# A change to a kernel

A Trainium2 kernel in raw Bass. Each change is traced through the code before it is run; then its result is given, and at the end why.

## The inputs

From the reference program:

~~~python
D_MODEL = 1024
BATCH = 1
SEQ = 1024
DEPTH = 2
DEC_BATCH = 8
DEC_SEQ = 1
PAST_LEN = 2048
PAGE_SIZE = 128
N_EVEN = (DEPTH + 1) // 2
N_ODD = DEPTH // 2
HA = 4
DA = D_MODEL // (4 * HA)
DVA = 2 * DA
HB = 4
DKB = D_MODEL // (2 * HB)
DVB = D_MODEL // (2 * HB)
C_QKV_B = 2 * HB * DKB + HB * DVB
GDN_CONV = 4
GDN_CHUNK = 64
D_CONV = D_MODEL
CONV_W = 31
D_FF = -(-8 * D_MODEL // (3 * 256)) * 256
NUM_BUCKETS = 32
MAX_DISTANCE = 128
QBLOCK = 128
RMS_EPS = 1e-6
LN_EPS = 1e-5
IN_SIZES = (HA * 2 * DA, HA * 2 * DA, HA * DVA, C_QKV_B, HB * DVB, HB, HB)
IN_COLS = sum(IN_SIZES)
IN_SPLITS = tuple(int(s) for s in np.cumsum(IN_SIZES)[:-1])
MIX_OUT = HA * DVA + HB * DVB
kernel_name = 'hybrid_diffattn_gdn_conformer_step'
~~~

The reference program's inputs, by name, type and shape:

~~~text
x_prompt: float32 [1, 1024, 1024]
x_sample: float32 [8, 1, 1024]
cache_attn_k: float32 [1, 160, 128, 4, 128]
cache_attn_v: float32 [1, 160, 128, 4, 128]
page_table: int32 [8, 16]
state_gdn_conv: float32 [1, 8, 3, 1536]
state_gdn_s: float32 [1, 8, 4, 128, 128]
state_conv_buf: float32 [1, 8, 30, 1024]
norm_mix: float32 [2, 1024]
norm_ffn: float32 [2, 1024]
norm_final: float32 [1024]
w_in: float32 [1, 1024, 3592]
w_out: float32 [1, 1024, 1024]
gdn_conv_w: float32 [1, 4, 1536]
gdn_A_log: float32 [1, 4]
gdn_dt_bias: float32 [1, 4]
gdn_norm_w: float32 [1, 128]
lam_q1: float32 [1, 64]
lam_k1: float32 [1, 64]
lam_q2: float32 [1, 64]
lam_k2: float32 [1, 64]
diff_subln_w: float32 [1, 128]
rel_bias: float32 [32, 4]
conv_w_pw1: float32 [1, 1024, 2048]
conv_b_pw1: float32 [1, 2048]
conv_w_dw: float32 [1, 31, 1024]
conv_b_dw: float32 [1, 1024]
conv_ln_g: float32 [1, 1024]
conv_ln_b: float32 [1, 1024]
conv_w_pw2: float32 [1, 1024, 1024]
conv_b_pw2: float32 [1, 1024]
ffn_w_gate: float32 [2, 1024, 2816]
ffn_w_up: float32 [2, 1024, 2816]
ffn_w_down: float32 [2, 2816, 1024]
~~~

## The kernel

This version passes the check below. Parts that the changes do not touch are left out, as marked.

~~~python
import math
from contextlib import ExitStack
import numpy as np
import concourse.bass as bass
from concourse import mybir
F32, I32, U8, F32R = mybir.dt.float32, mybir.dt.int32, mybir.dt.uint8, mybir.dt.float32r
ALU = mybir.AluOpType
ACT = mybir.ActivationFunctionType
AX = mybir.AxisListType
ds = bass.ds
P = 128
D = 1024
KD = D // P
# ... lines 14 to 16 left out
TT = T + B
NCH = 3
CH = TT // NCH
# ... lines 20 to 35 left out
V_MIX0, V_MIX1, V_FFN0, V_FFN1, V_FIN, V_BA, V_BG, V_BDW, V_LG, V_LB, V_BPW2, V_WDW = range(12)
# ... lines 37 to 66 left out
class Chain:
    def __init__(self, eng, sem):
        self.eng, self.sem, self.n, self.i, self.per = eng, sem, 0, None, 0
    def __call__(self, ins):
        ins.then_inc(self.sem, 1)
        self.n += 1
        self.eng.wait_ge(self.sem, self.n if self.i is None else self.i * self.per + self.n)
    def lagged(self, ins):
        ins.then_inc(self.sem, 1)
        self.n += 1
        self.eng.wait_ge(self.sem, self.n - 1 if self.i is None else self.i * self.per + (self.n - 1))
    def settle(self):
        self.eng.wait_ge(self.sem, self.n if self.i is None else self.i * self.per + self.n)
    def enter(self, i, per_round):
        self.i, self.per, self.start = i, per_round, self.n
    def leave(self, rounds):
        assert self.n - self.start == self.per, (self.n - self.start, self.per)
        self.n = self.start + rounds * self.per
        self.i = None
class Marks:
    def __init__(self, sem, **steps):
        self.sem, self.steps = sem, steps
    def wait(self, eng, name, n=1):
        before = list(self.steps)[:list(self.steps).index(name)]
        eng.wait_ge(self.sem, sum(self.steps[x] for x in before) + n)
class Gemm:
    def __init__(self, sems, rounds, last=(2, 5, 8, 11)):
        self.full, self.free = sems["full"], sems["free"]
        self.last = last
        self.per, self.rounds = last[3] + 1, rounds
        self.jobs0 = sems["jobs"]
        sems["jobs"] += self.per * rounds
    def grant(self, eng, parities):
        if self.jobs0 == 0:
            for p in parities:
                eng.sem_inc(self.free[p], 3)
    def wait_bank(self, pe, i, j):
        pe.wait_ge(self.free[j % 2], i * (self.per // 2) + (self.jobs0 // 2 + j // 2 + 1))
    def wait_full(self, eng, i, j):
        eng.wait_ge(self.full, i * self.per + (self.jobs0 + j + 1))
    def wait_read(self, eng, i, j):
        self.wait_pair(eng, i, j, j % 2)
    def wait_pair(self, eng, i, j, parity):
        eng.wait_ge(self.free[parity], i * (self.per // 2) + (self.jobs0 // 2 + j // 2 + 4))
    def wait_all_read(self, eng):
        for p in (0, 1):
            eng.wait_ge(self.free[p], 3 + (self.jobs0 + self.rounds * self.per) // 2)
def build(nc, a, o):
    with ExitStack() as ctx:
        def sb(name, shape, dt=F32):
            return ctx.enter_context(nc.sbuf_tensor(name, shape, dt))
        def sem(name):
            return ctx.enter_context(nc.semaphore(name))
        bank = ctx.enter_context(nc.psum_tensor("bank", [P, 8, 512], F32))
        place = {"res_a": -(-nc.sbuf_base // 32) * 32}
        res_a = sb("res_a", [P, KD, TT])
        res_b = sb("res_b", [P, KD, TT])
# ... lines 124 to 130 left out
        rstd = sb("rstd", [P, NCH, CH])
# ... lines 132 to 138 left out
        vec = sb("vec", [P, KD, NV])
        gcw = sb("gcw", [P, 12, GW])
        gst = sb("gst", [P, 12, B, GW - 1])
        sbias = sb("sbias", [P, 3, H])
        gate0 = sb("gate0", [P, 2, H])
        hw = sb("hw", [P, 2])
        lam = sb("lam", [P, 8])
        pages = sb("pages", [1, P], I32)
        place["aw"] = -(-nc.sbuf_base // 32) * 32
        aw = sb("aw", [P, B, PG, H])
        gnew = sb("gnew", [P, 12, GW - 1 + B])
        wba = sb("wba", [P, KD, 32])
        fold = sb("fold", [P, 2 * H])
        sq = sb("sq", [P, 12, B])
        probs = sb("probs", [P, B, PG, 2 * H])
        state = sb("state", [P, H, P])
        state_flat = state[:].rearrange("p h e -> p (h e)")
        small = sb("small", [P, 512])
        park = nc.dram_tensor("park", (P, KD * TT), F32, kind="Internal")
        vn_rows = nc.dram_tensor("vn_rows", (1, B * H * P), F32, kind="Internal")
        brow = nc.dram_tensor("brow", (P, H, 384), F32, kind="Internal")
        brow_one = nc.dram_tensor("brow_one", (1, H, 384), F32, kind="Internal")
        decay_rows_out = nc.dram_tensor("decay_rows", (NB * H, P), F32, kind="Internal")
        def tiles(n0, n):
            return big[:, n0 * TT:(n0 + n) * TT].rearrange("p (n t) -> p n t", n=n)
        def flat(off, *shape, parts=P):
            n = int(np.prod(shape))
            v = big[0:parts, off:off + n]
            names = "abc"[:len(shape)]
            if len(shape) == 1:
                return v
            return v.rearrange(f"p ({' '.join(names)}) -> p {' '.join(names)}", **{k: s for k, s in zip(names[1:], shape[1:])})
        def vcol(v, k):
            return vec[:, k, v:v + 1]
        xrows = flat(8192, NB, D)
        merge_words = flat(16384, 2 * LEVELS * P).bitcast(I32)
        ROWS = 16384 + 2 * LEVELS * P
        vrows = flat(ROWS, D, parts=NV)
        grows = flat(ROWS + D, CQ, parts=GW)
        srows = flat(ROWS + D + CQ, CQ, parts=B * (GW - 1))
        hot = flat(ROWS + D + 2 * CQ, 384, parts=NBUCKET)
        aw_room = aw[:].rearrange("p b g h -> p (b g h)")
        hots = aw_room[0:NBUCKET, 0:3 * P].rearrange("p (a m) -> p a m", a=3)
        rel = aw_room[0:NBUCKET, 384:384 + H]
        lamv = aw_room[0:DA, 392:396]
# ... lines 184 to 190 stand in the diff
        xt_act = sem("xt_act")
        xt_dve = sem("xt_dve")
        set_mm = sem("set_mm")
        lam_prod = sem("lam_prod")
        set_dve = sem("set_dve")
        lam_exp = sem("lam_exp")
        bias_io = sem("bias_io")
        dve_step, pool_step = sem("dve_step"), sem("pool_step")
        w_in = [sem(f"w_in{s}") for s in range(4)]
        w_rounds = [0, 0]
        n_sq, n_acc = sem("n_sq"), sem("n_acc")
        n_mm = sem("n_mm")
        n_log = sem("n_log")
        n_rstd = sem("n_rstd")
        n_out = sem("n_out")
        LN_EXP = "natural_log_exp_and_others"
        def chunk(c):
            return slice(c * CH, (c + 1) * CH)
        def norm_square(act, nn, c, m, x):
            q = 3 * nn + c
            if m == 0 and q:
                act.wait_ge(n_mm, q)
            elif m == 1 and q:
                act.wait_ge(n_acc, 3 * q)
            elif m >= 2:
                act.wait_ge(n_acc, 3 * q + m - 1)
            s = 2 * min(m, 1)
            act.activation(tmp[:, s:s + 2, :], x[:, 2 * m:2 * m + 2, chunk(c)], ACT.Square).then_inc(n_sq, 1)
        def norm_squares(act, nn, c, x, ready=None):
            for m in range(KD // 2):
                if ready:
                    ready(c, m)
                norm_square(act, nn, c, m, x)
        def norm_add_one(dve, nn, c, m):
            q = 3 * nn + c
            dve.wait_ge(n_sq, 4 * q + m + 1)
            if m >= 2:
                dve.wait_ge(n_acc, 3 * q + m - 1)
            dve.tensor_tensor(tmp[:, 0:2, :], tmp[:, 0:2, :], tmp[:, 2:4, :], ALU.add).then_inc(n_acc, 1)
        def norm_add(dve, nn, c):
            for m in range(1, KD // 2):
                norm_add_one(dve, nn, c, m)
        def norm_mm(pe, nn, c):
            q = 3 * nn + c
            pe.wait_ge(n_acc, 3 * q + 3)
# ... lines 236 to 240 left out
        def norm_root(act, nn, c, eps=1e-6, at=None):
            q = 3 * nn + c
            act.wait_ge(n_mm, q + 1)
            act.activation(rstd[:, c, :], bank[:, 6 + q % 2 if at is None else at, 0:CH], ACT.Ln, scale=1.0 / D, bias=eps).then_inc(n_log, 1)
            act.wait_ge(n_log, q + 1)
            act.activation(rstd[:, c, :], rstd[:, c, :], ACT.Exp, scale=-0.5).then_inc(n_rstd, 1)
        def norm_apply(dve, nn, c, x, out, wv, ks=range(KD)):
            dve.wait_ge(n_rstd, 3 * nn + c + 1)
            for k in ks:
                dve.scalar_tensor_tensor(out[:, k, chunk(c)], x[:, k, chunk(c)], vcol(wv, k), rstd[:, c, :],
                                         ALU.mult, ALU.mult).then_inc(n_out, 1)
        def load_slab(sp, g, i, s, source, before):
            if not isinstance(i, int):
                g.wait_full(sp, i, g.last[s] - g.per)
            elif i:
                g.wait_full(sp, i - 1, g.last[s])
            elif before is not None:
                before.wait_full(sp, before.rounds - 1, before.last[s])
            w = source(i, s)
            sp.dma_start(wring[:, s, 0:w.shape[1], :], w).then_inc(w_in[s], 16)
        def stream(sp, g, source, before, room={}):
            for s in range(4):
                if s in room:
                    room[s]()
                load_slab(sp, g, 0, s, source, before)
            with sp.Fori(1, g.rounds) as i:
                for s in range(4):
                    load_slab(sp, g, i, s, source, before)
        def job(pe, g, i, j, slots, rhs, ready=None):
            g.wait_bank(pe, i, j)
            total, k = sum(n for _, n in slots), 0
            for s, n in slots:
                for kk in range(n):
                    if ready:
                        ready(k)
                    mm = pe.matmul(bank[:, j % 6, 0:CH], wring[:, s, kk, :], rhs(k, j), start=(k == 0), stop=(k == total - 1))
                    k += 1
            mm.then_inc(g.full, 1)
            return mm
        def wait_slab(pe, i, s):
            pe.wait_ge(w_in[s], 16 * (i + w_rounds[1] + 1))
        def cols(w, n):
            return w.rearrange("(k p) n -> p k n", p=P)[:, :, ds(n * P, P)]
        g_sems = {"full": sem("job_full"), "free": [sem("bank_free_even"), sem("bank_free_odd")], "jobs": 0}
        g_att = Gemm(g_sems, 3)
        w_in0 = a["w_in"].rearrange("e k n -> (e k) n")
        blk = ctx.enter_context(nc.Block())
# ... lines 288 to 294 stand in the diff
            for n in range(3):
                rows(n)
            slab(0)
            for n in range(3, NB):
                rows(n)
            for n in range(1, 4):
                slab(n)
            lams = [a[k].rearrange("o (d u) -> (o d) u", u=1) for k in ("lam_q1", "lam_q2", "lam_k1", "lam_k2")]
            rest = [(grows, a["gdn_conv_w"].rearrange("o w d -> (o w) d")),
                    (srows, a["state_gdn_conv"].rearrange("o b w d -> (o b w) d")), (triu[:], a["c_triu"]), (causal[:], a["c_causal"]),
                    (merge_words, a["c_merge"]), (halves[:].rearrange("p a m -> p (a m)"), a["c_halves"]),
                    (hot, a["c_hot"]), (hots.rearrange("p a m -> p (a m)"), a["c_hots"]), (rel, a["rel_bias"]),
                    (pages[:], a["page_table"].rearrange("(o b) g -> o (b g)", o=1)),
                    (gate0[:, 0, :], a["gdn_A_log"].broadcast_to([P, H])), (gate0[:, 1, :], a["gdn_dt_bias"].broadcast_to([P, H])),
                    (hw[:, 0:1], a["diff_subln_w"].rearrange("o (d u) -> (o d) u", u=1)),
                    (hw[:, 1:2], a["gdn_norm_w"].rearrange("o (d u) -> (o d) u", u=1))]
            rest += [(lamv[:, q:q + 1], lams[q]) for q in range(4)]
            assert 16 * len(rest) == CONSTS
            for dst, src in rest:
                sp.dma_start(dst, src).then_inc(const_in, 16)
        CONSTS = 16 * 18
        VECS = 16 * 9
        def setup_act_loads(act):
            act.dma_start(vrows[V_MIX0:V_MIX0 + 2, :], a["norm_mix"]).then_inc(x_in[0], 16)
            act.dma_start(xsrows, a["x_sample"].rearrange("b o d -> (b o) d")).then_inc(vecs_in, 16)
            rows = [(a["norm_ffn"], V_FFN0, 2), (a["norm_final"].rearrange("(o d) -> o d", o=1), V_FIN, 1),
                    (a["conv_b_pw1"].rearrange("o (g d) -> (o g) d", g=2), V_BA, 2), (a["conv_b_dw"], V_BDW, 1),
                    (a["conv_ln_g"], V_LG, 1), (a["conv_ln_b"], V_LB, 1), (a["conv_b_pw2"], V_BPW2, 1),
                    (a["conv_w_dw"].rearrange("o w d -> (o w) d"), V_WDW, CW)]
            for src, r, m in rows:
# ... lines 325 to 332 stand in the diff
            for k in range(KD):
                mm = pe.transpose(bank[:, TURN[n] + k // 4, k % 4 * P:(k % 4 + 1) * P], xrows[:, n, k * P:(k + 1) * P], ident[:, :])
            mm.then_inc(xt_full, 1)
        def token_copy_act(act, n):
            act.wait_ge(xt_full, n + 1)
            act.activation(res_a[:, 0:4, n * P:(n + 1) * P], bank[:, TURN[n], :].rearrange("p (k t) -> p k t", k=4), ACT.Copy).then_inc(xt_act, 1)
        def token_copy_dve(dve, n):
            dve.wait_ge(xt_full, n + 1)
            dve.tensor_copy(res_a[:, 4:8, n * P:(n + 1) * P], bank[:, TURN[n] + 1, :].rearrange("p (k t) -> p k t", k=4)).then_inc(xt_dve, 1)
        def tokens_there(eng, n):
            eng.wait_ge(xt_act, n)
            eng.wait_ge(xt_dve, n)
        def att_dst(i, t, c):
# ... lines 346 to 352 stand in the diff
        x_parked = sem("x_parked")
        ATT_X, ATT_W = 12 * TT, 20 * TT
        att_xh = rounded("att_xh", "big", ATT_X, [P, KD, TT])
        att_xl = rounded("att_xl", "res_a", 0, [P, KD, TT])
        att_wh = [rounded(f"att_wh{u}", "big", ATT_W + u * D, [P, D]) for u in range(2)]
        att_wl = [rounded(f"att_wl{s}", "wring", s * SLAB * P, [P, D]) for s in range(4)]
        att_raw = [wring[:].rearrange("p s k n -> p s (k n)")[:, s, 0:D] for s in range(4)]
        wh_done, w_cut = sem("wh_done"), sem("w_cut")
        xh_done, x_cut = sem("xh_done"), sem("x_cut")
        ATT_UNITS = 8
        def att_cut_high(act, n):
            i, s = n // 4, n % 4
            act.wait_ge(w_in[s], 16 * (i + 1))
            if n >= 6:
                g_att.wait_full(act, (n - 2) // 4, g_att.last[(n - 2) % 4])
            act.activation(att_wh[n % 2][:, :], att_raw[s], ACT.Copy).then_inc(wh_done, 1)
        def att_cut_low(pool, n):
            pool.wait_ge(wh_done, n - 3)
            pool.tensor_tensor(att_wl[n % 4][:, :], att_raw[n % 4], att_wh[n % 2][:, :].bitcast(F32), ALU.subtract).then_inc(w_cut, 1)
        def att_tokens_high(act, c):
            act.activation(att_xh[:, :, chunk(c)], res_b[:, :, chunk(c)], ACT.Copy).then_inc(xh_done, 1)
        def att_tokens_low(dve, c):
            dve.wait_ge(xh_done, c + 1)
            dve.tensor_tensor(att_xl[:, :, chunk(c)], res_b[:, :, chunk(c)], att_xh[:, :, chunk(c)].bitcast(F32), ALU.subtract).then_inc(x_cut, 1)
        def pe_part1(pe):
            g = g_att
            def cut_job(n, c):
                i, s = n // 4, n % 4
                j = NCH * s + c
                if c == 0:
                    pe.wait_ge(w_cut, n - 3)
                if n == 4:
                    pe.wait_ge(x_cut, c + 1)
                g.wait_bank(pe, i, j)
                for k in range(KD):
                    wh_, wl_ = att_wh[n % 2][:, k * P:(k + 1) * P], att_wl[s][:, k * P:(k + 1) * P]
                    xh_, xl_ = att_xh[:, k, chunk(c)], att_xl[:, k, chunk(c)]
                    pe.matmul(bank[:, j % 6, 0:CH], wh_, xh_, start=(k == 0), stop=False)
                    pe.matmul(bank[:, j % 6, 0:CH], wh_, xl_, start=False, stop=False)
                    mm = pe.matmul(bank[:, j % 6, 0:CH], wl_, xh_, start=False, stop=(k == KD - 1))
                mm.then_inc(g.full, 1)
            def small_turns():
                pe.wait_ge(const_in, CONSTS)
                pe.wait_ge(n_log, 2)
                for k in range(12):
                    pe.transpose(bank[:, 7, k * GW:(k + 1) * GW], grows[:, k * P:(k + 1) * P], ident[0:GW, 0:GW])
                R = B * (GW - 1)
                for k in range(12):
                    mm = pe.transpose(bank[:, 7, 64 + k * R:64 + (k + 1) * R], srows[:, k * P:(k + 1) * P], ident[0:R, 0:R])
                mm.then_inc(set_mm, 1)
            def small_products():
                pe.wait_ge(n_log, 3)
                pe.wait_ge(lam_prod, 1)
                pe.wait_ge(ones_set, 1)
                for r in range(3):
                    pe.matmul(bank[:, 6, 448 + r * H:448 + (r + 1) * H], hots[:, r, :], rel, start=True, stop=True)
                pe.matmul(bank[:, 6, 480:482], ones[0:DA, :], lamp, start=True, stop=True)
                pe.matmul(bank[0:H, 6, 0:384], rel, hot, start=True, stop=True).then_inc(set_mm, 1)
            def vector_turns():
                pe.wait_ge(vecs_in, VECS)
                pe.wait_ge(xt_act, 6)
                pe.wait_ge(xt_dve, 6)
                for k in range(KD):
                    pe.transpose(bank[:, 7, k * NV:(k + 1) * NV], vrows[:, k * P:(k + 1) * P], ident[0:NV, 0:NV])
                for k in range(KD):
                    mm = pe.transpose(bank[:, 7, 448 + k * B:448 + (k + 1) * B], xsrows[:, k * P:(k + 1) * P], ident[0:B, 0:B])
                mm.then_inc(set_mm, 1)
            def round_job(c, s):
                if c == 0:
                    wait_slab(pe, 0, s)
                job(pe, g, 0, 4 * c + s, [(s, KD)], lambda k, j: res_b[:, k, chunk(j // 4)],
                    lambda k: pe.wait_ge(n_out, KD * c + k + 1) if s == 0 else None)
            for n in range(3):
                token_turn(pe, n)
            for k in range(KD):
# ... lines 428 to 436 stand in the diff
            token_turn(pe, 5)
            round_job(0, 1)
# ... lines 439 to 447 stand in the diff
            norm_mm(pe, 0, 2)
            round_job(1, 1)
            small_turns()
            round_job(1, 2)
            round_job(1, 3)
            small_products()
            for s in range(4):
                round_job(2, s)
            for n in range(4, 4 * g.rounds):
                for c in range(NCH):
                    cut_job(n, c)
            w_rounds[1] += g.rounds
        def act_part1(act):
            act.preload_act_table_set(LN_EXP)
            setup_act_loads(act)
            g_att.grant(act, [0])
            for n in range(3):
# ... lines 465 to 488 stand in the diff
            att_cut_high(act, 5)
            for n in range(4, 4 * g_att.rounds):
                for j in range(NCH * (n % 4), NCH * (n % 4 + 1)):
                    if j % 2 == 0:
                        copy_job(act, n // 4, j, j // NCH, j % NCH)
                if n + 2 < 4 * g_att.rounds:
                    att_cut_high(act, n + 2)
        def dve_part1(dve, step):
            dve.memset(ones[:], 1.0).then_inc(ones_set, 1)
            dve.memset(wba[:], 0.0).then_inc(ones_set, 1)
# ... lines 499 to 525 stand in the diff
                    dve.tensor_copy(merge[:].rearrange("p a l m -> p (a l m)"), merge_words)
                if j == 5:
                    dve.wait_ge(set_mm, 3)
                    dve.tensor_copy(gcw[:].rearrange("p k v -> p (k v)"), bank[:, 7, 0:12 * GW])
                    dve.tensor_copy(gst[:].rearrange("p k b w -> p (k b w)"), bank[:, 7, 64:64 + 12 * B * (GW - 1)])
                if j == 7:
                    dve.wait_ge(set_mm, 4)
                    dve.tensor_copy(sbias[:].rearrange("p r h -> p (r h)"), bank[:, 6, 448:448 + 3 * H])
                    dve.memset(bsb[:, 256:384], NEG)
                    dve.tensor_copy(bsb[:, 0:256], bank[0:H, 6, 0:256])
                    step(dve.tensor_copy(lam[:, 0:2], bank[:, 6, 480:482]))
                    dve.sem_inc(set_dve, 1)
                    dve.wait_ge(x_parked, 16)
                    for c in range(2):
                        att_tokens_low(dve, c)
                if j == 9:
                    att_tokens_low(dve, 2)
            dve.wait_ge(lam_exp, 1)
            step(dve.tensor_tensor(lam[:, 4:5], lam[:, 3:4], lam[:, 2:3], ALU.subtract))
            step(dve.tensor_scalar(lam[:, 5:6], lam[:, 4:5], LAM0, None, ALU.subtract))
            for i in range(1, g_att.rounds):
                for j in range(1, g_att.per, 2):
                    copy_job(dve, i, j, j // NCH, j % NCH)
        def z_slab(sp, n):
            if n < 2:
                g_att.wait_full(sp, g_att.rounds - 1, g_att.last[n])
            else:
                sp.wait_ge(z_full, NCH * (n - 1))
            sp.dma_start(wring[:, n % 2, 0:KD, :], cols(w_in0, 24 + n)).then_inc(z_in[n % 2], 16)
        def sp_part1(sp):
            setup_sp(sp)
            sp.wait_ge(n_out, NCH * KD)
            sp.dma_start(park.ap(), res_a[:].rearrange("p k t -> p (k t)")).then_inc(x_parked, 16)
            source = lambda i, s: cols(w_in0, i * 4 + s)
            for s in range(4):
                g_att.wait_full(sp, 0, 8 + s)
                sp.dma_start(wring[:, s, 0:KD, :], source(1, s)).then_inc(w_in[s], 16)
            for s in range(4):
                g_att.wait_full(sp, 1, g_att.last[s])
                sp.dma_start(wring[:, s, 0:KD, :], source(2, s)).then_inc(w_in[s], 16)
            sp.wait_ge(x_parked, 16)
            for n in range(2):
                z_slab(sp, n)
        def pool_part1(pool, step):
            pool.wait_ge(set_dve, 3)
            pool.dma_start(brow_one.ap().rearrange("q h m -> (q h) m"), bsb).then_inc(bias_io, 16)
# ... lines 572 to 574 left out
            for n in range(4, 4 * g_att.rounds):
# ... lines 576 to 583 left out
        vtok = res_a[:].rearrange("p k t -> p (k t)")[:, 4 * TT:4 * TT + NB * 512].rearrange("p (n e) -> p n e", n=NB)
        skv = flat(16480, 2, 512, parts=B)
        def kv_pe(pe):
            g_att.wait_all_read(pe)
# ... lines 588 to 625 left out
        mix = res_a
# ... lines 627 to 646 left out
        z_in, z_before, z_full, z_read = x_in[0:2], (48, 32), sem("z_full"), sem("z_read")
# ... lines 648 to 677 left out
        def att_pool(pool):
            g_att.wait_full(pool, g_att.rounds - 1, g_att.per - 1)
            pool.dma_start(biasT, bass.AP(tensor=brow, offset=P - 1, ap=[[H * 384 - 1, P], [384, H], [1, 256]])).then_inc(bias_io, 16)
        def att_pe(pe):
# ... lines 682 to 726 left out
            def z_products(f0, f1):
                for f in range(f0, f1):
# ... lines 729 to 734 left out
                    mm = pe.matmul(bank[:, 7, 0:CH], wring[:, n % 2, k, :], res_b[:, k, chunk(c)], start=(k == 0), stop=(k == KD - 1))
# ... lines 736 to 756 left out
        vflat = res_a[:].rearrange("p k t -> p (k t)")
# ... lines 758 to 825 left out
        def att_dve(dve, step):
# ... lines 827 to 858 left out
            def output_norm(h):
                dve.wait_ge(o_root, 2 * h + 2)
                dve.tensor_tensor(osb[h % 2], osb[h % 2], ssq.unsqueeze(2).to_broadcast([P, NB, P]), ALU.mult).then_inc(o_normed, 1)
# ... lines 862 to 902 left out
        l2_buf = [rstd[:].rearrange("p c t -> p (c t)")[:, 0:T], tmp[:].rearrange("p s c -> p (s c)")[:, 0:T]]
# ... lines 904 to 926 left out
        def gdn_in_sp(sp):
# ... lines 928 to 931 left out
            for s in range(4):
# ... lines 933 to 936 left out
                load_slab(sp, g_gdn, 0, s, lambda i, s: cols(w_in0, 12 + s), g_att)
# ... lines 938 to 941 left out
        def gdn_in_pe(pe):
# ... lines 943 to 947 left out
            for c in range(NCH):
                for k in range(KD):
                    q = k % 4
                    mm = pe.matmul(bank[32 * q:32 * (q + 1), (4, 5, 3)[c], 0:CH], wba[:, k, :], res_b[:, k, chunk(c)], start=(k < 4), stop=(k >= 4))
# ... lines 952 to 984 left out
            for J in range(g.per * g.rounds):
# ... lines 986 to 998 left out
                if J == g.per * g.rounds - 1:
# ... lines 1000 to 1003 left out
                pe.wait_ge(g.free[J % 2], g.jobs0 // 2 + J // 2 + (2 if J >= 4 else 1))
                for k in range(KD):
                    mm = pe.matmul(bank[:, J % 4, 0:CH], wring[:, n % 4, k, :], res_b[:, k, chunk(c)], start=(k == 0), stop=(k == KD - 1))
# ... lines 1007 to 1014 left out
        def gdn_in_act(act):
# ... lines 1016 to 1066 left out
            JOBS = g.per * g.rounds
            for J in range(JOBS):
# ... lines 1069 to 1075 left out
                act.activation(raw[:, n % 2, GW - 1 + c * CH:GW - 1 + (c + 1) * CH], bank[:, J % 4, 0:CH], ACT.Copy).then_inc(g.free[J % 2], 1)
# ... lines 1077 to 1111 left out
        def gdn_in_pool(pool):
# ... lines 1113 to 1115 left out
            def query(b):
                if b >= 2:
                    pool.wait_ge(qb_full, b - 1)
                pool.tensor_tensor(diagq[:, b % 2], ident[:].unsqueeze(1).to_broadcast([P, H, P]),
                                   sq[:, 0:H, b:b + 1].to_broadcast([P, H, P]), ALU.mult).then_inc(qb_diag, 1)
# ... lines 1121 to 1168 left out
        def gdn_in_dve(dve, step):
# ... lines 1170 to 1179 left out
            def score(p):
# ... lines 1181 to 1184 left out
                step.lagged(dve.tensor_tensor(ring[:, pp % 4], ring[:, pp % 4], bank[:, 6 + b % 2, :].unsqueeze(1).to_broadcast([P, 2, 512]), ALU.mult))
# ... lines 1186 to 1190 left out
            def gates_in():
                dve.wait_ge(ba_copied, NCH)
                dve.tensor_tensor(bad, ba[:, T:TT].unsqueeze(1).to_broadcast([P, 2 * H, B]),
                                  fold[:].unsqueeze(2).to_broadcast([P, 2 * H, B]), ALU.mult).then_inc(gate_marks.sem, 1)
            def gates_raw():
# ... lines 1196 to 1199 left out
                step(dve.tensor_tensor(ga, graw[:, :, H:2 * H], gate0[:, 1, :].unsqueeze(1).to_broadcast([P, NG, H]), ALU.add))
# ... lines 1201 to 1203 left out
                for m in range(2):
                    last = dve.scalar_tensor_tensor(ov[:, :, :, m], bank[:, 4, 448 + m * 32:448 + (m + 1) * 32].rearrange("p (h b) -> p b h", h=H), DA ** -0.5,
                                                    sbias[:, 2, :].unsqueeze(1).to_broadcast([P, B, H]), ALU.mult, ALU.add)
                last.then_inc(sm_dve_marks.sem, 1)
            def gates_out():
# ... lines 1209 to 1212 left out
                dve.scalar_tensor_tensor(gg, gsp, -1.0, decay_a.unsqueeze(1).to_broadcast([P, NG, H]), ALU.mult, ALU.mult).then_inc(gcol_marks.sem, 1)
# ... lines 1214 to 1223 left out
            def bias_pages():
                zv = zb.rearrange("p (g h m) -> p g h m", g=PG, h=H)
                for m in range(2):
                    dve.tensor_copy(zv[:, 0:PG - 1, :, m], sbias[:, 1, :].unsqueeze(1).to_broadcast([P, PG - 1, H]))
# ... lines 1228 to 1246 left out
            step(dve.scalar_tensor_tensor(pflat.rearrange("p (b x) -> p b x", b=B), pflat.rearrange("p (b x) -> p b x", b=B), DA ** -0.5,
                                          zb.unsqueeze(1).to_broadcast([P, B, PG * 2 * H]), ALU.mult, ALU.add))
# ... lines 1249 to 1275 left out
        def sm_subtract(dve, step):
            sm_pe_marks.wait(dve, "sm_bmax", 1)
            step(dve.tensor_copy(bmx, bank[:, 7, 320:320 + X]))
            mb = bmx.rearrange("p (b x) -> p b x", b=B).unsqueeze(2).to_broadcast([P, B, PG, 2 * H])
# ... lines 1280 to 1284 left out
        def sm_scale(dve, step):
# ... lines 1286 to 1291 left out
            step(dve.tensor_tensor(probs[:], probs[:], coef.rearrange("p (b x) -> p b x", b=B).unsqueeze(2).to_broadcast([P, B, PG, 2 * H]), ALU.mult))
# ... lines 1293 to 1296 left out
        def sample_taps(dve, step):
            dve.wait_ge(gnew_in, 12)
            e = tiles(0, 12)[:, :, T:TT]
            for q in range(GW):
                src = gst[:, :, :, q] if q < GW - 1 else gnew[:, :, GW - 1:GW - 1 + B]
                w = gcw[:, :, q:q + 1].to_broadcast([P, 12, B])
# ... lines 1303 to 1308 left out
        rb = res_b[:].rearrange("p k t -> p (k t)")
# ... lines 1310 to 1315 left out
        rstd_flat = rstd[:].rearrange("p c t -> p (c t)")
# ... lines 1317 to 1356 left out
        def chunk_sp(sp):
# ... lines 1358 to 1362 left out
            def slab(n):
                if n >= 4:
                    sp.wait_ge(w_in[n % 4], 16 * (g_att.rounds + g_gdn.rounds + 1))
# ... lines 1366 to 1398 left out
        def chunk_pool(pool):
            def identity(c):
                if c >= 2:
                    pool.wait_ge(x_full[c % 2], xs(c - 2, NL - 1))
                pool.tensor_copy(inv[c % 2], ident[:].unsqueeze(1).to_broadcast([P, H, P])).then_inc(inv_id, 1)
# ... lines 1404 to 1410 left out
            g_gdn.wait_full(pool, 0, g_gdn.rounds * g_gdn.per - 1)
# ... lines 1412 to 1491 left out
        x, xn = res_b, res_a
# ... lines 1493 to 1506 left out
        def x_back_sp(sp, c):
# ... lines 1508 to 1513 left out
            sp.dma_start(res_b[:, :, chunk(c)], src[:, :, chunk(c)]).then_inc(x_back, 16)
# ... lines 1515 to 1724 left out
        def chunk_act(act):
# ... lines 1726 to 1784 left out
            def outputs_out(c):
# ... lines 1786 to 1788 left out
                act.activation(res_a[:, H:2 * H, c * P:(c + 1) * P], b4(6), ACT.Copy).then_inc(oc_copied, 1)
# ... lines 1790 to 1838 left out
        def chunk_dve(dve, step):
# ... lines 1840 to 1870 left out
            def merge_into(out, src, lv, odd):
                m = merge[:, odd, lv, :].rearrange("p (n two s) -> p n two s", two=2, s=1 << lv)[:, :, odd, :]
                return dve.copy_predicated(halves_of(out, lv, odd), m.unsqueeze(1).to_broadcast([P, H, P >> (lv + 1), 1 << lv]), halves_of(src, lv, odd))
# ... lines 1874 to 1988 left out
        def out_read(eng, J):
            g_out.wait_read(eng, J // 12, J % 12)
        def out_pe(pe):
            def job_out(J):
# ... lines 1993 to 2002 left out
                pe.wait_ge(g_out.free[J % 2], g_out.jobs0 // 2 + J // 2 + (2 if J >= 4 else 1))
# ... lines 2004 to 2078 left out
        def out_act(act, f, cut):
# ... lines 2080 to 2114 left out
            norm_root(act, f.nn, 0)
            stream_high(act, f, 0)
            norm_squares(act, f.nn, 1, x, ready)
            norm_root(act, f.nn, 1)
# ... lines 2119 to 2123 left out
        def out_dve(dve, step):
            def add(J):
# ... lines 2126 to 2129 left out
                dve.tensor_tensor(d, d, bank[:, J % 4, 0:CH], ALU.add).then_inc(g_out.free[J % 2], 1)
# ... lines 2131 to 2190 left out
            norm_add(dve, f0.nn, 0)
# ... lines 2192 to 2221 left out
            norm_apply(dve, f0.nn, 0, x, x_scaled, V_FFN0)
            stream_low(dve, f0, 0)
            norm_add(dve, f0.nn, 1)
# ... lines 2225 to 2227 left out
            norm_apply(dve, f0.nn, 1, x, x_scaled, V_FFN0)
# ... lines 2229 to 2232 left out
            norm_add(dve, f0.nn, 2)
# ... lines 2234 to 2238 left out
        xh = rounded("xh", "res_a", 0, [P, KD, TT])
# ... lines 2240 to 2287 left out
        full, free = g_sems["full"], g_sems["free"]
        FIRST_JOB = g_sems["jobs"]
        def lin(i, per, c):
            if isinstance(i, tuple):
                return i[0] * (2 * per) + (per * i[1] + c)
            return i * per + c
# ... lines 2294 to 2305 left out
        def wait_job(eng, p, i, o):
            eng.wait_ge(full, lin(i, 12, off(p, i) + o + 1))
        def wait_job_read(eng, p, i, o):
            J = off(p, i) + o
            eng.wait_ge(free[J % 2], lin(i, 6, J // 2 + 4))
        def wait_reads_before(eng, p, i, o, parity):
            eng.wait_ge(free[parity], lin(i, 6, (off(p, i) + o) // 2 + 3))
        def wait_job_bank(pe, p, i, o):
            J = off(p, i) + o
            pe.wait_ge(free[J % 2], lin(i, 6, J // 2 + 2))
# ... lines 2316 to 2341 left out
        def sum_mm(pe, nn, c):
            q = nq(nn, c)
            pe.wait_ge(n_acc, 3 * q + 3)
            pe.wait_ge(n_out, KD * (q - 1))
# ... lines 2346 to 2348 left out
        def root(act, nn, c, eps=1e-6):
            q = nq(nn, c)
            act.wait_ge(n_mm, q + 1)
            act.activation(rstd[:, c, :], norm_bank(nn, c), ACT.Ln, scale=1.0 / D, bias=eps).then_inc(n_log, 1)
            act.wait_ge(n_log, q + 1)
            act.activation(norm_bank(nn, c), rstd[:, c, :], ACT.Exp, scale=-0.5).then_inc(n_rstd, 1)
        def apply(dve, nn, c, src, dst, wv, ks=range(KD)):
            dve.wait_ge(n_rstd, nq(nn, c) + 1)
            for k in ks:
                dve.scalar_tensor_tensor(dst[:, k, :], src[:, k, :], vcol(wv, k), norm_bank(nn, c), ALU.mult, ALU.mult).then_inc(n_out, 1)
# ... lines 2359 to 2361 left out
        def high_norm(act, kind, c, s, nn):
            for v in range(2):
                high(act, s, v, n_out, KD * nq(nn, c) + HK * (v + 1))
        def low(eng, kind, c, s, vs=(0, 1)):
            for v in vs:
                eng.wait_ge(xh_done, stream_count(kind, c) + v + 1)
                eng.wait_ge(x_cut, stream_count(kind, c) + v)
                eng.tensor_tensor(xl[:, HK * v:HK * (v + 1), chunk(s)], x_scaled[:, HK * v:HK * (v + 1), chunk(s)],
# ... lines 2370 to 2374 left out
        def late_sp(sp):
# ... lines 2376 to 2390 left out
            def body(p, i):
# ... lines 2392 to 2394 left out
                elif i:
# ... lines 2396 to 2449 left out
        def late_pe(pe):
# ... lines 2451 to 2473 left out
            def pw1(c):
                for x in range(2 * KD):
                    s, J = PW1_UNIT[c] + x, PW1_JOB[c] + x
                    pe.wait_ge(w_cut, ATT_UNITS + s + 1)
                    pe.wait_ge(free[J % 2], J // 2 + 2)
# ... lines 2479 to 2481 left out
            def pw2(c):
                for n in range(KD):
                    s, J = PW2_UNIT[c] + n, PW2_JOB[c] + n
                    pe.wait_ge(w_cut, ATT_UNITS + s + 1)
                    pe.wait_ge(free[J % 2], J // 2 + 2)
                    columns_job(pe, J, s, CONV_SLOT[c], halves_cut(pe, 2, c) if n == 0 else None)
            def history(u):
                pe.wait_ge(hist_in, 32)
                pe.wait_ge(n_out, KD * NCH * 2)
# ... lines 2491 to 2494 left out
            def mean(c):
                q = nq(3, c)
                pe.wait_ge(mean_summed, (KD - 1) * (c + 1))
                pe.wait_ge(n_out, KD * (q - 1))
# ... lines 2499 to 2502 left out
            def last_rows():
                pe.wait_ge(n_out, KD * (nq(4, 1) + 1))
                J = PW1_JOB[2] + 2 * KD - 1
                pe.wait_ge(free[J % 2], J // 2 + 4)
# ... lines 2507 to 2509 left out
            def rows_out(n):
                if n == 0:
                    pe.wait_ge(n_out, KD * (nq(5, 1) + 1))
# ... lines 2513 to 2515 left out
                for k in range(KD):
                    pe.wait_ge(n_out, KD * nq(5, (n * P + P - 1) // CH) + k + 1)
# ... lines 2518 to 2611 left out
        def late_act(act):
            def cut_at(s, per=0, i=0, where=None):
                act.wait_ge(raw_in[s % WQ], lin(i, per, 16 * (s // WQ + 1)))
# ... lines 2615 to 2617 left out
            def silu(p, i, t, o):
# ... lines 2619 to 2621 left out
                act.activation(gates_tmp[:, t, :], job_bank(off(p, i) + o), ACT.Silu).then_inc(free[0], 1)
# ... lines 2623 to 2645 left out
            def gate(c, n):
                J = PW1_JOB[c] + 2 * n
                act.wait_ge(full, J + 1)
                act.wait_ge(free[0], J // 2 + 3)
                act.wait_ge(free[1], J // 2 + (3 if n < 2 else 2))
                act.activation(gates_tmp[:, n % 2, :], job_bank(J), ACT.Sigmoid, bias=vcol(V_BG, n)).then_inc(free[0], 1)
# ... lines 2652 to 2663 left out
            def pw2(c):
# ... lines 2665 to 2667 left out
                act.wait_ge(free[(PW2_JOB[c] + KD - 1) % 2], (PW2_JOB[c] + KD - 1) // 2 + 4)
                act.wait_ge(free[(PW2_JOB[c] + KD - 2) % 2], (PW2_JOB[c] + KD - 2) // 2 + 4)
# ... lines 2670 to 2678 left out
            def swish(c):
                d = conv_columns(c)
                for k in range(KD):
                    act.wait_ge(n_out, KD * nq(3, c) + k + 1)
                    act.activation(d[:, k, :], d[:, k, :], ACT.Silu, bias=vcol(V_LB, k)).then_inc(ln_silu, 1)
# ... lines 2684 to 2829 left out
        def late_pool(pool):
# ... lines 2831 to 2846 left out
            def mean_sum(c, pairs):
                cs = x_scaled[:, :, chunk(CONV_SLOT[c])]
                for m in pairs:
                    pool.wait_ge(pair_conv, KD // 2 * c + m + 1)
                    for n in (2 * m, 2 * m + 1):
                        if n:
# ... lines 2853 to 2855 left out
                            elif c:
# ... lines 2857 to 2892 left out
        def late_dve(dve, step):
            acc = [bank[:, 4, :], bank[:, 5, :]]
            def hidden(p, i, t, o):
# ... lines 2896 to 2901 left out
                dve.tensor_tensor(hl[:, :], d, hh[:, :].bitcast(F32), ALU.subtract).then_inc(free[1], 1)
            def add(p, i, n, o=2):
# ... lines 2904 to 2907 left out
                dve.tensor_tensor(d, d, job_bank(J), ALU.add).then_inc(free[J % 2], 1)
# ... lines 2909 to 2924 left out
            def conv(count):
                for r in range(min(count, NTAPS - tap[1])):
# ... lines 2927 to 2932 left out
                    if q == 0:
                        step.lagged(dve.tensor_scalar(s, src, col, vcol(V_BDW, k), ALU.mult, ALU.add))
# ... lines 2935 to 2943 left out
            def glu_job(c, n):
                J = PW1_JOB[c] + 2 * n + 1
                dve.wait_ge(full, J + 1)
                dve.wait_ge(free[0], J // 2 + 4)
                dve.scalar_tensor_tensor(glu[:, n, HIST:GC], job_bank(J), vcol(V_BA, n), gates_tmp[:, n % 2, :], ALU.add, ALU.mult).then_inc(free[1], 1)
            def glu_read(n, c):
                J = PW1_JOB[c] + 2 * n + 1
                dve.wait_ge(free[1], J // 2 + 4)
            def pw1(c):
# ... lines 2953 to 2959 left out
                for n in range(KD):
# ... lines 2961 to 2963 left out
                    elif c and n == 3:
                        apply(dve, 4, c - 1, x[:, :, chunk(c - 1)], x_scaled[:, :, chunk(SLOT[c + 2])], V_FFN1)
                    elif n and n < KD - 1:
# ... lines 2967 to 2969 left out
                if c == 2:
# ... lines 2971 to 2973 left out
                    step(dve.tensor_tensor(cs, glu[:, :, HIST + TP:GC], vec[:, :, V_WDW + HIST].unsqueeze(2).to_broadcast([P, KD, B]), ALU.mult))
                    step(dve.tensor_tensor(cs, cs, ssum8, ALU.add))
                    step(dve.tensor_tensor(cs, cs, vec[:, :, V_BDW].unsqueeze(2).to_broadcast([P, KD, B]), ALU.add))
            def pw2(c):
                for n in range(KD):
# ... lines 2979 to 2981 left out
                    dve.scalar_tensor_tensor(d, job_bank(J), vcol(V_BPW2, n), d, ALU.add, ALU.add).then_inc(free[J % 2], 1)
# ... lines 2983 to 3002 left out
            def history():
                dve.wait_ge(hist_copied, 4)
                wd = vec[:, :, V_WDW:V_WDW + HIST].unsqueeze(2).to_broadcast([P, KD, B, HIST])
# ... lines 3006 to 3092 left out
            for k in range(KD):
                dve.scalar_tensor_tensor(x_scaled[:, k, CH:CH + Y_OLD], x[:, k, 2 * CH - Y_OLD:2 * CH], vcol(V_FIN, k),
# ... lines 3095 to 3124 left out
        def final_pe(pe):
# ... lines 3126 to 3134 left out
            for e in range(2):
                pe.wait_ge(free[e], 3 + NJOBS // 2)
            pe.wait_ge(n_log, q + 1)
            for k in range(KD):
                pe.wait_ge(n_out, KD * q + k + 1)
# ... lines 3140 to 3261 left out
~~~

## The check

Each version is built for the chip and then run in the instruction-level simulator with its race detector on. The run must end, and the outputs must be finite and agree with the reference within bounds. A version can fail by a data race, a semaphore race, a deadlock, NaN or inf, wrong values, a read of memory that it has not written, or a refusal by the build. The simulator fills memory that was never written with NaN and refuses most reads of bytes that still belong to an earlier tile. The race detector takes semaphore waits and drains, with what follows from them, as order. Queue order serves between TensorE's matmuls and transposes, except in the row-tile case below; on another engine it does not order a compute instruction's write after an earlier compute instruction's read, whatever the distance. It also counts as data races, when nothing orders them, two engines on one PSUM bank and 32-partition quadrant, reads included; two matmuls from different row tiles of one tiling mode into one bank and quadrant; and two Pool instructions in which different Q7 cores both read or both write the same 16 partitions, the cores being counted from each operand's start partition. A wait on an engine's compute instruction covers its earlier compute instructions. Most reads of SBUF or PSUM bytes last written under another tensor's name are refused, padding included.

## Change 1, to the kernel above

~~~diff
--- before.py
+++ after.py
@@ -184,7 +184,8 @@
         lamp = aw_room[0:DA, 396:398]
         xsrows = probs[:].rearrange("p b g x -> p (b g x)")[0:B, :]
         bsb = small[0:H, 0:384]
-        x_in = [sem("x_in0"), sem("x_in1"), sem("x_in2")]
+        x_in = [sem("x_in0"), sem("x_in1"), sem("x_in2"), sem("x_in3")]
+        first_scaled = sem("first_scaled")
         vecs_in, const_in = sem("vecs_in"), sem("const_in")
         ones_set = sem("ones_set")
         xt_full = sem("xt_full")
@@ -288,7 +289,7 @@
         def setup_sp(sp):
             xp = a["x_prompt"].rearrange("o (n p) d -> p (o n) d", p=P)
             def rows(n):
-                sp.dma_start(xrows[:, n, :], xp[:, n, :]).then_inc(x_in[0 if n == 0 else 1 if n < 3 else 2], 16)
+                sp.dma_start(xrows[:, n, :], xp[:, n, :]).then_inc(x_in[0 if n == 0 else 1 if n < 3 else 2 if n == 3 else 3], 16)
             def slab(s):
                 sp.dma_start(wring[:, s, 0:KD, :], cols(w_in0, s)).then_inc(w_in[s], 16)
             sp.dma_start(ident[:], a["c_ident"]).then_inc(x_in[0], 16)
@@ -325,8 +326,8 @@
                 act.dma_start(vrows[r:r + m, :], src).then_inc(vecs_in, 16)
         TURN = [0, 2, 4, 4, 4, 6, 4, 4]
         def token_turn(pe, n):
-            if n in (0, 1, 3):
-                pe.wait_ge(x_in[(0, 1, None, 2)[n]], (48, 32, None, 80)[n])
+            if n in (0, 1, 3, 4):
+                pe.wait_ge(x_in[(0, 1, None, 2, 3)[n]], (48, 32, None, 16, 64)[n])
             if n >= 3:
                 pe.wait_ge(xt_act, 4 if n == 5 else n)
                 pe.wait_ge(xt_dve, 4 if n == 5 else n)
@@ -346,7 +347,9 @@
             return big[:, ds(i * (4 * TT) + (t * TT + c * CH), CH)]
         def copy_job(eng, i, j, t, c):
             g_att.wait_full(eng, i, j)
-            if j % 2 == 0:
+            if i == 0 and c == 0:
+                eng.tensor_tensor(att_dst(i, t, c), bank[:, j % 6, 0:CH], rstd[:, 0, :], ALU.mult).then_inc(g_att.free[j % 2], 1)
+            elif j % 2 == 0:
                 eng.activation(att_dst(i, t, c), bank[:, j % 6, 0:CH], ACT.Copy).then_inc(g_att.free[0], 1)
             else:
                 eng.tensor_copy(att_dst(i, t, c), bank[:, j % 6, 0:CH]).then_inc(g_att.free[1], 1)
@@ -428,9 +431,9 @@
                 mm = pe.transpose(bank[:, 7, k * 2:k * 2 + 2], vrows[V_MIX0:V_MIX0 + 2, k * P:(k + 1) * P], ident[0:2, 0:2])
             mm.then_inc(set_mm, 1)
             pe.wait_ge(ones_set, 1)
+            round_job(0, 0)
+            token_turn(pe, 3)
             norm_mm(pe, 0, 0)
-            token_turn(pe, 3)
-            round_job(0, 0)
             token_turn(pe, 4)
             pe.wait_ge(n_log, 1)
             pe.wait_ge(set_dve, 1)
@@ -439,9 +442,9 @@
             token_turn(pe, 6)
             vector_turns()
             round_job(0, 2)
-            token_turn(pe, 7)
             pe.wait_ge(set_dve, 2)
             norm_mm(pe, 0, 1)
+            token_turn(pe, 7)
             round_job(0, 3)
             tokens_there(pe, NB)
             round_job(1, 0)
@@ -465,24 +468,27 @@
                 token_copy_act(act, n)
             tokens_there(act, 3)
             norm_squares(act, 0, 0, res_a)
+            token_copy_act(act, 3)
             norm_root(act, 0, 0)
-            for n in range(3, 6):
+            for n in range(4, 6):
                 token_copy_act(act, n)
             tokens_there(act, 6)
             norm_squares(act, 0, 1, res_a)
             token_copy_act(act, 6)
+            norm_root(act, 0, 1)
             token_copy_act(act, 7)
-            norm_root(act, 0, 1)
             tokens_there(act, NB)
             act.wait_ge(set_dve, 2)
             norm_squares(act, 0, 2, res_a)
             norm_root(act, 0, 2)
-            for j in range(0, g_att.per, 2):
+            act.wait_ge(g_att.free[0], 5)
+            for j in range(4, g_att.per, 2):
                 copy_job(act, 0, j, j % 4, j // 4)
                 if j == 8:
                     act.wait_ge(set_dve, 3)
                     act.activation(lam[:, 2:4], lam[:, 0:2], ACT.Exp).then_inc(lam_exp, 1)
                     act.wait_ge(n_out, NCH * KD)
+                    act.wait_ge(first_scaled, 1)
                     for c in range(NCH):
                         att_tokens_high(act, c)
                     att_cut_high(act, 4)
@@ -499,27 +505,32 @@
             g_att.grant(dve, [1])
             for n in range(3):
                 token_copy_dve(dve, n)
-            norm_add_one(dve, 0, 0, 1)
             dve.wait_ge(set_mm, 1)
             step(dve.tensor_copy(vec[:, :, V_MIX0:V_MIX0 + 2], bank[:, 7, 0:2 * KD].rearrange("p (k v) -> p k v", k=KD)))
             dve.sem_inc(set_dve, 1)
-            norm_add_one(dve, 0, 0, 2)
-            norm_add_one(dve, 0, 0, 3)
-            norm_apply(dve, 0, 0, res_a, res_b, V_MIX0)
-            for n in range(3, 7):
+            tokens_there(dve, 3)
+            for k in range(KD):
+                dve.tensor_scalar(res_b[:, k, chunk(0)], res_a[:, k, chunk(0)], vcol(V_MIX0, k), None, ALU.mult).then_inc(n_out, 1)
+                if k % 2 and k < KD - 1:
+                    norm_add_one(dve, 0, 0, k // 2 + 1)
+            for n in range(3, 6):
                 token_copy_dve(dve, n)
+            norm_add(dve, 0, 1)
+            token_copy_dve(dve, 6)
             dve.wait_ge(set_mm, 2)
             dve.wait_ge(n_out, KD)
             step(dve.tensor_copy(vec[:].rearrange("p k v -> p (k v)"), bank[:, 7, 0:KD * NV]))
             step(dve.tensor_copy(res_a[:, :, T:TT], bank[:, 7, 448:448 + KD * B].rearrange("p (k b) -> p k b", k=KD)))
             dve.sem_inc(set_dve, 1)
-            norm_add(dve, 0, 1)
             token_copy_dve(dve, 7)
             norm_apply(dve, 0, 1, res_a, res_b, V_MIX0)
             norm_add(dve, 0, 2)
             norm_apply(dve, 0, 2, res_a, res_b, V_MIX0)
-            for j in range(1, g_att.per, 2):
+            for j in (0, 1, 2, 3, 5, 7, 9, 11):
                 copy_job(dve, 0, j, j % 4, j // 4)
+                if j == 3:
+                    dve.tensor_tensor(res_b[:, :, chunk(0)], res_b[:, :, chunk(0)], rstd[:, 0, :].unsqueeze(1).to_broadcast([P, KD, CH]),
+                                      ALU.mult).then_inc(first_scaled, 1)
                 if j == 1:
                     dve.wait_ge(const_in, CONSTS)
                     dve.tensor_tensor(lamp, lamv[:, 0:2], lamv[:, 2:4], ALU.mult).then_inc(lam_prod, 1)
~~~

### Trace

1. Hunks in diff order.
 - `x_in` gains a fourth semaphore, and `first_scaled` is new.
 - `rows(n)`: row 3 goes to `x_in[2]`, rows 4 to 7 to `x_in[3]`.
 - `token_turn`: n=3 waits 16 and n=4 waits 64.
 - `copy_job`: i=0, c=0 becomes a `tensor_tensor` with `rstd[:, 0, :]`.
 - PE: `round_job(0, 0)` (bank 0) now precedes turn 3 (banks 4, 5) and `norm_mm(pe, 0, 0)` (bank 6). `norm_mm(pe, 0, 1)` (bank 7) now precedes turn 7.
 - ACT: `token_copy_act(act, 3)` moves before root 0, and root 1 moves before copy 7. The copy loop starts at 4 after `free[0] >= 5`, and a `first_scaled` wait is added.
 - DVE: chunk 0 is written as x·w only, with the norm adds interleaved. Norm 1's adds move earlier. DVE takes jobs 0, 1, 2, 3, 5, 7, 9, 11. After job 3, `res_b` chunk 0 is multiplied by `rstd`.

2. Input counts. `x_in[0]` still gets ident, row 0 and norm_mix, 48. `x_in[1]` gets rows 1 and 2, 32. `x_in[2]` gets 16 and `x_in[3]` gets 4·16 = 64. Each wait asks for its full total, so partial DMA increments cannot satisfy it. Turns 5 to 7 follow turn 4 on PE. `z_in` takes `x_in[0:2]` with (48, 32), which is unchanged.

3. Does job 0 write bank 0 while ACT still reads turn 0 from it? `wait_bank` asks `free[0] >= 1`, which the grant of 3 meets at once, so it protects nothing. The protection is `n_out >= 1`. DVE issues its first `tensor_scalar` only after `tokens_there(dve, 3)`, meaning ACT copies 0 to 2 and DVE copies 0 to 2 are complete. That also covers banks 1, 2 and 3 for jobs 1 to 3.

4. Operands of the new `tensor_scalar`. `vcol(V_MIX0, k)` is a [P,1] fp32 column of `vec`. It is written by the `step(...)` copy from bank 7, and `step` waits for it. `res_a[:, k, 0:344]` lies in token tiles 0 to 2 (columns 0 to 383), covered by `tokens_there`. The form with `None` as second scalar already appears for `lam[:, 5:6]`. There are eight increments of `n_out`, the same total as the removed `norm_apply`.

5. Norm 0 adds. k=1, 3, 5 give m=1, 2, 3; k=7 gives none. ACT's squares: m=0 and m=1 need nothing, m=2 needs `n_acc >= 1`, m=3 needs `n_acc >= 2`. DVE's add m waits `n_sq >= m+1`. The chain runs to n_acc=3 with neither side stuck.

6. PE's early order. Job 0 needs slab 0 and n_out 1 to 8. Turn 3 needs xt counts of 3. `norm_mm` 0 needs n_acc 3. ACT copies tile 3 before waiting for `n_mm >= 1`, so turn 4, which asks for xt counts of 4, is met. DVE copies tile 3 after its eight products. Turn 5 writes banks 6 and 7 after `n_log >= 1` (Ln has read bank 6) and `set_dve >= 1` (the vec copy has read bank 7). Lines 236 to 240 inside `norm_mm` are not printed.

7. Norm 1, possible cycle. ACT's squares need xt 6/6. DVE has copied tiles 3, 4 and 5 before `norm_add(dve, 0, 1)`, so that holds. Square m=0 needs `n_mm >= 1`, m=1 needs `n_acc >= 3`. DVE then copies tile 6 (PE's turn 6 needs only xt 6) and waits `set_mm >= 2`; `vector_turns` needs only xt 6. DVE raises set_dve to 2, PE runs norm_mm 1 with n_acc 6, and ACT, having copied tile 6, runs root 1. Turn 7 asks xt 7/7, already reached before root 1. ACT and DVE then copy tile 7. No cycle appears.

8. Bank 7 around norm 1: vector turns write it, DVE reads it before set_dve=2, norm_mm 1 writes it, Ln reads it, and `small_turns` waits `n_log >= 2`. The vec rewrite, which could overwrite columns the products still read, follows `dve.wait_ge(n_out, KD)`. That closes the write after read.

9. Buffer `tmp`: chunk 1's first square overwrites `tmp[:, 0:2]` only after n_mm 1, so PE has read it; m=1 waits for n_acc 3. Moving the adds earlier in DVE's queue leaves these waits intact.

10. `free[0]` now has two incrementers. Grant gives 3, DVE job 0 gives 4, DVE job 2 gives 5; ACT waits for 5 before job 4 gives 6. Is the grant ordered before DVE's increment? DVE waits `full >= 1`, and PE's job 0 waited on the grant. PE asks 4 for job 6, 5 for job 8, 6 for job 10: jobs 0, 2 and 4 respectively. Every value has one possible source, and later waits on `free[0]` cover DVE's writes through ACT's wait. `free[1]` remains DVE's.

11. Job 0 to 3 copies. `tensor_tensor` runs only from DVE, since ACT starts at j=4 where c=1. It has one PSUM input and one SBUF input, both at partition 0. `rstd[:, 0, :]` is ordered by `norm_apply`'s `n_rstd >= 2` and 3. Later rounds have i nonzero and keep the old branches.

12. Values: W^T(x·w) multiplied per token column by rstd equals the former product, because rstd is constant along the contraction. The job's columns and the rstd columns are both tokens 0 to 343.

13. Rescaling `res_b` chunk 0. Could PE still be reading it? DVE's j=3 copy waited `full >= 4`; jobs 0 to 3 are then done, and jobs 4 onward read chunks 1 and 2. DVE's own eight writes are ordered, since job 0 waited `n_out >= 8`. ACT's cut of all chunks waits `first_scaled >= 1`, the low cuts wait on `xh_done`, and PE's cut jobs wait on `x_cut`. The old condition `n_out >= 24` alone would have been too early, and the new wait supplies the missing order.

14. Progress at the end of round 0. DVE reaches job 0 after root 2, which needs norm_mm 2 behind job 4 (free[0] ≥ 3, granted). Job 6 needs DVE job 0; job 7 needs job 1. `small_products` needs lam_prod from j=1. Job 8 needs job 2 and job 9 job 3. ACT at j=8 waits set_dve 3, raised in DVE's j=7 before it waits for `xh_done`. `first_scaled` came at j=3. Job 10 needs ACT job 4, job 11 DVE job 5. All resolve.

15. Space: no buffer is added. Two semaphores are added; the kernel's full total cannot be formed from the printed lines.

16. Weighing: no fault was found. The riskiest new access is the in-place scaling of `res_b` chunk 0, closed by `g_att.wait_full(eng, i, j)` at j=3 on one side and `act.wait_ge(first_scaled, 1)` on the other. Remaining doubt lies in the unprinted waits in `norm_mm` and the semaphore total. The forecast is a pass.

Verdict before the run: it passes the check (chance of passing: 88 in 100).

### Result

The version passed the check. It also gave the right result on a Trainium2 chip.

## Why change 1 passed

A near version failed with a semaphore race:

~~~text
SemaphoreRace: PE (I-2519) waits for semaphore $129 bank_free_even >= 4, which can be met by Activation (I-17101) (incremented it to 4) and also by DVE (I-20863) (incremented it to 5), DVE (I-20870) (incremented it to 6): on hardware the wait may pass after either.
~~~

From that version to this one:

~~~diff
--- before.py
+++ after.py
@@ -443,7 +443,7 @@
             vector_turns()
             round_job(0, 2)
-            token_turn(pe, 7)
             pe.wait_ge(set_dve, 2)
             norm_mm(pe, 0, 1)
+            token_turn(pe, 7)
             round_job(0, 3)
             tokens_there(pe, NB)
@@ -476,10 +476,11 @@
             norm_squares(act, 0, 1, res_a)
             token_copy_act(act, 6)
+            norm_root(act, 0, 1)
             token_copy_act(act, 7)
-            norm_root(act, 0, 1)
             tokens_there(act, NB)
             act.wait_ge(set_dve, 2)
             norm_squares(act, 0, 2, res_a)
             norm_root(act, 0, 2)
+            act.wait_ge(g_att.free[0], 5)
             for j in range(4, g_att.per, 2):
                 copy_job(act, 0, j, j % 4, j // 4)
@@ -513,6 +514,8 @@
                 if k % 2 and k < KD - 1:
                     norm_add_one(dve, 0, 0, k // 2 + 1)
-            for n in range(3, 7):
+            for n in range(3, 6):
                 token_copy_dve(dve, n)
+            norm_add(dve, 0, 1)
+            token_copy_dve(dve, 6)
             dve.wait_ge(set_mm, 2)
             dve.wait_ge(n_out, KD)
@@ -520,5 +523,4 @@
             step(dve.tensor_copy(res_a[:, :, T:TT], bank[:, 7, 448:448 + KD * B].rearrange("p (k b) -> p k b", k=KD)))
             dve.sem_inc(set_dve, 1)
-            norm_add(dve, 0, 1)
             token_copy_dve(dve, 7)
             norm_apply(dve, 0, 1, res_a, res_b, V_MIX0)
~~~

The easiest place to break was the even bank semaphore. DVE now copies even jobs 0 and 2, while ACT copies 4, 6, 8 and 10, and both engines increment `g_att.free[0]`. PE's `wait_bank` asks 6 // 2 + 1 = 4 before job 6 writes bank 0, the bank from which DVE reads job 0. The line that keeps this right is `act.wait_ge(g_att.free[0], 5)`. The grant gives 3, DVE's jobs 0 and 2 give 4 and 5, and only then can ACT's job 4 give 6.

The near version lacked that line. Its message names the wait `bank_free_even >= 4`, met by an Activation increment to 4 and also by DVE increments to 5 and 6. Likely these are ACT's copy of job 4 and DVE's copies of jobs 0 and 2. PE could then pass with bank 0 still unread. That one increment may stand in for another comes from the message; the counts come from the code.

The other new risk is scaling `res_b` chunk 0 in place. DVE's `wait_full` for job 3 puts it after PE's reads by jobs 0 to 3, and `act.wait_ge(first_scaled, 1)` puts ACT's cuts after it. Versions without these lines were not run.

The trace in hindsight. The forecast was right. Step 10 decided it: grant 3, DVE to 4 and 5, ACT from 6, against PE's 4, 5 and 6 for jobs 6, 8 and 10. The near version's message confirms this as the real hazard. Step 13 closes the second one.

Step 7 is false in "`vector_turns` needs only xt 6": it also has `pe.wait_ge(vecs_in, VECS)`, met by input DMAs, so the conclusion of no cycle stands.

The pass settles for this checker the open doubts of steps 6 and 15: the unprinted part of `norm_mm` and the semaphore total. The chip result was right too.

To carry over. When some copies of a job sequence move to another engine while both engines increment one counting semaphore, check for each wait that every increment it does not count is ordered after the wait or after the increments it counts, and look for what gives that order, such as a wait that makes the second engine start after the first engine's share.
